# A change to a kernel

A Trainium2 kernel in raw Bass. Each change is traced through the code before it is run; then its result is given, and at the end why.

## The inputs

From the reference program:

~~~python
D_MODEL = 1024
BATCH = 1
SEQ = 1024
DEPTH = 1
GRID_W = 64
CTX_LEN = 256
N_BRANCH = 4
D_A = D_MODEL // 2
SC_K = 3
D_NA = D_MODEL // 2
NA_HEADS = 8
NA_HD = D_NA // NA_HEADS
NA_KH = 8
NA_KW = 16
D_HY = D_MODEL // 2
HY_EMB = 33
HY_FH = 64
HY_SHIFT = 0.05
HY_FAST = 0.3
HY_SLOW = 1.5
HY_TARGET = 1e-2
D_CF = D_MODEL // 2
CF_K = 31
D_FF = ((8 * D_MODEL + 3 * 256 - 1) // (3 * 256)) * 256
EPS = 1e-6
OFF_A = 0
OFF_Q = OFF_A + 3 * D_A
OFF_K = OFF_Q + D_NA
OFF_V = OFF_K + D_NA
OFF_HY = OFF_V + D_NA
OFF_CF = OFF_HY + 3 * D_HY
OFF_G = OFF_CF + 2 * D_CF
N_IN = OFF_G + N_BRANCH * D_MODEL
kernel_name = 'hybrid_conv_na_hyena_conformer_dit_block'
_drawn_inputs = setup_inputs
def setup_inputs(seed: int = 0) -> dict:
    key = jax.random.key(seed)
    k = jax.random.split(key, 34)
    L = DEPTH
    def nrm(i, shape, scale):
        return jax.random.normal(k[i], shape, jnp.float32) * scale
    return {
        'x': nrm(0, (BATCH, SEQ, D_MODEL), 1.0),
        'c': nrm(1, (BATCH, D_MODEL), 1.0),
        'ctx': nrm(2, (BATCH, CTX_LEN, D_MODEL), 1.0),
        'c_ctx': nrm(3, (D_MODEL,), 1.0),
        'w_mod': nrm(4, (L, D_MODEL, 6 * D_MODEL), 0.5 * D_MODEL ** -0.5),
        'b_mod': nrm(5, (L, 6 * D_MODEL), 0.02),
        'g_norm1': 1.0 + nrm(6, (L, D_MODEL), 0.05),
        'g_norm2': 1.0 + nrm(7, (L, D_MODEL), 0.05),
        'w_in': nrm(8, (L, D_MODEL, N_IN), D_MODEL ** -0.5),
        'conv_a': nrm(9, (L, SC_K, D_A), SC_K ** -0.5),
        'w_a_out': nrm(10, (L, D_A, D_MODEL), D_A ** -0.5),
        'q_gain': 1.0 + nrm(11, (L, NA_HD), 0.05),
        'k_gain': 1.0 + nrm(12, (L, NA_HD), 0.05),
        'rpb': nrm(13, (L, NA_HEADS, 2 * NA_KH - 1, 2 * NA_KW - 1), 0.2),
        'w_na_out': nrm(14, (L, D_NA, D_MODEL), D_NA ** -0.5),
        'conv_h': nrm(15, (L, SC_K, 3 * D_HY), SC_K ** -0.5),
        'filt_w1': nrm(16, (L, HY_EMB, HY_FH), HY_EMB ** -0.5),
        'filt_b1': nrm(17, (L, HY_FH), 0.1),
        'filt_w2': nrm(18, (L, HY_FH, HY_FH), HY_FH ** -0.5),
        'filt_b2': nrm(19, (L, HY_FH), 0.1),
        'filt_w3': nrm(20, (L, HY_FH, HY_FH), HY_FH ** -0.5),
        'filt_b3': nrm(21, (L, HY_FH), 0.1),
        'filt_w4': nrm(22, (L, HY_FH, 2 * D_HY), 0.1 * HY_FH ** -0.5),
        'filt_freq': 1.0 + nrm(23, (L, HY_FH), 0.05),
        'hy_skip': nrm(24, (L, D_HY), 0.5),
        'w_h_out': nrm(25, (L, D_HY, D_MODEL), D_HY ** -0.5),
        'conv_d': nrm(26, (L, CF_K, D_CF), CF_K ** -0.5),
        'conv_d_b': nrm(27, (L, D_CF), 0.02),
        'ln_g': 1.0 + nrm(28, (L, D_CF), 0.05),
        'ln_b': nrm(29, (L, D_CF), 0.02),
        'w_d_out': nrm(30, (L, D_CF, D_MODEL), D_CF ** -0.5),
        'w_o': nrm(31, (L, D_MODEL, D_MODEL), D_MODEL ** -0.5),
        'w_ffn_in': nrm(32, (L, D_MODEL, 2 * D_FF), D_MODEL ** -0.5),
        'w_ffn_out': nrm(33, (L, D_FF, D_MODEL), D_FF ** -0.5),
    }
def setup_inputs(seed=0):
    import zlib
    import numpy as np
    out = dict(_drawn_inputs(seed))
    spreads = {}
    factors = {'ctx': 4.807,
     'g_norm2': 3.706,
     'q_gain': 8.0,
     'k_gain': 8.0,
     'rpb': 25.032,
     'filt_freq': 7.241,
     'conv_d_b': 8.0,
     'ln_g': 8.0,
     'ln_b': 23.1}
    for name, (base, spread) in spreads.items():
        noise = np.random.default_rng([zlib.crc32(name.encode()), seed]).standard_normal(out[name].shape)
        drawn = base * np.exp(spread * noise) if base else spread * noise
        out[name] = __import__('jax').numpy.asarray(drawn.astype(out[name].dtype))
    for name, factor in factors.items():
        out[name] = (out[name] * factor).astype(out[name].dtype)
    return out
~~~

## The kernel

This version passes the check below. Parts that the changes do not touch are left out, as marked.

~~~python
from contextlib import ExitStack, contextmanager
import numpy as np
import concourse.bass as bass
from concourse import mybir
F32 = mybir.dt.float32
F32R = mybir.dt.float32r
ALU = mybir.AluOpType
ACT = mybir.ActivationFunctionType
P = 128
T = 1024
C = 256
TC = T + C
D = 1024
KT = D // P
DB = 512
NB = DB // P
HALF = 512
HD = 64
HEADS = 8
GRID = 64
ROWS = T // GRID
WIN_H, WIN_W = 8, 16
NROW = 10
LOC = NROW * GRID
KEYS = LOC + C
XR = 18
# ... lines 27 to 35 left out
CK_IN = CK_KDFT + 2 * KT
N_CF, N_HY, N_A, N_QKV, N_G = 2 * NB, 3 * NB, 3 * NB, 3 * NB, NBR * KT
S_HY = N_CF
S_A = S_HY + N_HY
S_QKV = S_A + N_A
S_G = S_QKV + N_QKV
N_STRIP = S_G + N_G
CK_UDFT = CK_IN + N_STRIP
CK_IDFT = CK_UDFT + 2 * KT
CK_Y = CK_IDFT + 2 * KT
CK_WO = CK_Y + NBR * NB
CK_FFN = CK_WO + KT
# ... lines 48 to 55 left out
                  ("bmod", 6 * KT), ("c", 2 * KT), ("fb", 3), ("freq", 1), ("eps", 1)):
    VEC[_name] = _at
    _at += _n
NVEC = _at
# ... lines 60 to 66 stand in the diff
    def mark(self, ins):
        self.n += 1
        ins.then_inc(self.sem, 1)
    def wait(self):
        self.eng.wait_ge(self.sem, self.base + self.n)
    def done(self, ins):
        self.mark(ins)
        self.wait()
# ... lines 75 to 80 left out
            assert self.n == per, self.n
        self.base, self.n = start + count * per, 0
def layer_program(nc, w, wmod, xc, vec, mats, filt, win, gat, masks, out):
# ... lines 84 to 91 stand in the diff
        def sb(name, shape, dt=F32):
            return ctx.enter_context(nc.sbuf_tensor(name, shape, dt))
        def sem(name):
            return ctx.enter_context(nc.semaphore(name))
# ... lines 96 to 115 left out
        def at(name, kb, shape, dt=F32):
            size = int(np.prod(shape[1:])) * 4
            off = int(kb * KB)
            assert off + size <= room, (name, off + size, room)
            return nc.alloc_sbuf_tensor_at(name, shape, dt, offset=floor + off)
# ... lines 121 to 125 left out
        c_hi = at("c_hi", 96, [P, KT, C], F32R)
        c_lo = at("c_lo", 104, [P, KT, C], F32R)
# ... lines 128 to 134 left out
        xs = at("xs", 184, [P, 2, TC])
        rstd = at("rstd", 194, [P, TC])
# ... lines 137 to 141 left out
        f_h = at("f_h", 53, [64, T])
        eo = at("eo", 57, [P, 2, 2, DB])
        win_sb = at("win_sb", 65, [P, KT, DB])
# ... lines 145 to 154 stand in the diff
        q_v = at("q_v", 147, [P, TC])
        lsq = at("lsq", 96, [P, NB, T])
        l_r = at("l_r", 120, [P, T])
        l_v = at("l_v", 124, [P, T])
        l_t = at("l_t", 128, [P, T])
        u_f = at("u_f", 185, [P, NB, T])
# ... lines 161 to 178 stand in the diff
        ps_lo = at("ps_lo", 80, [P, KT, DB], F32R)
        k_sb = at("k_sb", 96, [P, 2, 2, DB])
        pw = at("pw", 136, [P, 2, 4, DB])
# ... lines 182 to 199 left out
        ht = at("ht", 160, [P, 4, HALF])
# ... lines 201 to 204 left out
        ps = ctx.enter_context(nc.psum_tensor("ps", [P, 8 * HALF], F32))
        def bank(b, n=1, width=None):
            return ps[:, b * HALF:b * HALF + (width or n * HALF)]
# ... lines 208 to 238 left out
        s_ev = sem("s_ev")
# ... lines 240 to 243 left out
        s_cvst = sem("s_cvst")
        s_cacc = sem("s_cacc")
        s_cev = sem("s_cev")
        s_qsq = sem("s_qsq")
        s_qones = sem("s_qones")
# ... lines 249 to 256 stand in the diff
        s_mfree = sem("s_mfree")
        s_modev = sem("s_modev")
        s_conv = sem("s_conv")
        s_l1 = sem("s_l1")
        s_lx = sem("s_lx")
        s_lsq = sem("s_lsq")
# ... lines 263 to 266 left out
        s_lz = sem("s_lz")
        s_zst = sem("s_zst")
        s_uld = sem("s_uld")
# ... lines 270 to 276 stand in the diff
        s_attr = sem("s_attr")
        s_anm = sem("s_anm")
        s_aexp = sem("s_aexp")
# ... lines 280 to 286 left out
        s_azst = sem("s_azst")
# ... lines 288 to 329 left out
        def row(t, i):
            return t[bass.ds(i, 1)].rearrange("o p t -> (o p) t")
# ... lines 332 to 335 left out
        def _(sp):
            def mod_chunk(n, slot):
                sp.dma_start(mraw[:, slot, :], wmod[n]).then_inc(s_mraw[slot], 16)
            sp.dma_start(f_sb[:, :], filt).then_inc(s_filt, 16)
            for k in range(KT):
                if k >= 2:
                    sp.wait_ge(s_ss, k - 1)
                sp.dma_start(xs[:, k % 2, :], xc[k]).then_inc(s_xs[k % 2], 16)
                for j in range(2):
                    if k >= 1:
                        sp.wait_ge(s_mused, 2 * k + j - 1)
                    mod_chunk(2 * k + j, j)
                if k == 4:
                    sp.dma_start(win_sb[:, :, :], win).then_inc(s_win, 16)
            def main_chunks(i, first=False):
                for j in range(4):
                    if not first:
                        sp.wait_ge(s_split, 4 * i + j - 3)
                    sp.dma_start(raw[:, j, :], w[4 * i + j]).then_inc(s_raw[j], 16)
            main_chunks(0, first=True)
            n_k = CK_IN // 4
            n_m = 32 // 4
            with sp.Fori(1, n_k) as i:
                main_chunks(i)
            main_chunks(n_k)
            for m in range(4):
                if m < 2:
                    sp.wait_ge(s_mused, 2 * KT)
                else:
                    sp.wait_ge(s_mfree, m - 1)
                mod_chunk(2 * KT + m, m % 2)
            with sp.Fori(n_k + 1, n_k + n_m) as i:
                main_chunks(i)
                for j in range(4):
                    m = 4 * (i - n_k) + j
                    sp.wait_ge(s_mfree, m - 1)
                    mod_chunk(2 * KT + m, j % 2)
# ... lines 373 to 401 stand in the diff
            with sp.Fori(CK_UDFT // 4 + 1, N_CHUNK // 4) as i:
                main_chunks(i)
            for d in range(KT):
                sp.wait_ge(s_foev, 2 * KT + d + 1)
                sp.dma_start(out[d], x1[:, d, :]).then_inc(s_out, 16)
            sp.wait_ge(s_out, 16 * KT)
        @block.gpsimd
        def _(pool):
            def split(i, first=False):
                for j in range(4):
# ... lines 412 to 415 left out
                    nc.gpsimd.tensor_tensor(gate0[:, 1:2], gate0[:, 0:1], gate0[:, 0:1], ALU.add)
                    nc.gpsimd.tensor_scalar(whi[:, j % 2, :], raw[:, j, :], 1.0, 0.0, ALU.mult,
                                            ALU.add).then_inc(s_hi, 1)
# ... lines 419 to 427 left out
        def _(pe):
            def chunk_in(n):
                pe.wait_ge(s_split, n + 1)
            def mm3(o, slot, k, hi, lo, start, stop):
                a, b = whi[:, slot, k * P:(k + 1) * P], wlo[:, slot, k * P:(k + 1) * P]
                nc.tensor.matmul(o, a, hi, start=start, stop=False)
                nc.tensor.matmul(o, a, lo, start=False, stop=False)
                return nc.tensor.matmul(o, b, hi, start=False, stop=stop)
            def strip(slot, b0, hi, lo, ks=KT, k0=0, sk=0, last=None):
                for half in range(2):
                    for k in range(ks):
                        t = slice(half * HALF, (half + 1) * HALF)
                        mm = mm3(bank(b0 + half), slot, sk + k, hi[:, k0 + k, t], lo[:, k0 + k, t],
# ... lines 441 to 490 left out
            def kdft(i, first=False):
                for j in range(2):
                    q = 2 * i + j
                    if not first:
                        pe.wait_ge(s_ev, q - 1)
# ... lines 496 to 505 left out
            def in_strip(n, j):
                chunk_in(CK_IN + n)
                pe.wait_ge(s_ev, n + KT - 1)
# ... lines 509 to 515 left out
            def q_ones(t):
                pe.wait_ge(s_qsq, t + 1)
                if t >= NB:
                    pe.wait_ge(s_cev, t - NB + 1)
# ... lines 520 to 522 left out
                for half in range(2):
                    mm = nc.tensor.matmul(bank(6 + half), heads, q_t[:, half * HALF:(half + 1) * HALF],
                                          start=True, stop=True)
                if t >= NB:
                    mm = nc.tensor.matmul(bank(4 + t % 2)[:, C:2 * C], heads, q_t[:, T:TC], start=True, stop=True)
                mm.then_inc(s_qones, 1)
            for t in range(N_QKV):
                n, j = S_QKV + t, t % 2
                if t == 0:
                    pe.wait_ge(s_modev, 1)
                if t >= NB:
                    chunk_in(CK_IN + n)
                    if t >= NB + 2:
                        pe.wait_ge(s_cev, t - NB - 1)
# ... lines 537 to 539 left out
                    for k in range(KT):
                        mm = mm3(bank(4 + j, width=C), j, k, c_hi[:, k, :], c_lo[:, k, :], k == 0, k == KT - 1)
# ... lines 542 to 547 left out
            pe.wait_ge(s_cev, 2 * NB)
            pe.wait_ge(s_ev, KT + S_G)
            def gate_half(hp, it):
                m, half = 8 * hp + it // 2, it % 2
                t = slice(half * HALF, (half + 1) * HALF)
                if half == 0:
                    chunk_in(CK_IN + S_G + m)
                pe.wait_ge(s_ev, KT + S_G + 16 * hp + it - 1)
                for k in range(KT):
                    mm = mm3(bank(half), it // 2 % 2, k, h_hi[:, k, t], h_lo[:, k, t], k == 0, k == KT - 1)
# ... lines 558 to 563 stand in the diff
                for t in range(2):
                    mm = nc.tensor.transpose(ps[:, 6 * HALF + t * P:6 * HALF + (t + 1) * P],
                                             a_vc[:, t * P:(t + 1) * P], ident)
# ... lines 567 to 582 stand in the diff
                else:
                    pe.wait_ge(s_aeva, 16 * hp + it)
                    pe.wait_ge(s_aevd, 16 * hp + it)
                pe.wait_ge(s_aexp, 16 * hp + it + 1)
                for b in range(7):
                    mm = nc.tensor.transpose(ps[:, 4 * HALF + b * P:4 * HALF + (b + 1) * P],
                                             a_s[:, it % 2, b * P:(b + 1) * P], ident)
                mm.then_inc(s_at, 1)
            def values(hp, it):
                e, rp = divmod(it, 8)
                pe.wait_ge(s_aeva, 16 * hp + it + 1)
                pe.wait_ge(s_aevd, 16 * hp + it + 1)
                if it >= 2:
# ... lines 596 to 602 stand in the diff
            with pe.Fori(0, NB) as hp:
                for it in range(16):
                    if it < 15:
# ... lines 606 to 618 left out
                for rp in range(8):
                    mm = nc.tensor.transpose(ps[:, 4 * HALF + rp * P:4 * HALF + (rp + 1) * P], a_o[:, rp, :], ident)
# ... lines 621 to 623 left out
            for half in range(2):
                for c in range(NB):
                    mm = nc.tensor.matmul(bank(4 + half), ones, cfo[:, c, half * HALF:(half + 1) * HALF],
# ... lines 627 to 629 left out
            pe.wait_ge(s_ev, KT + S_G + 2 * N_G)
# ... lines 631 to 636 left out
            for c in range(NB):
                pe.wait_ge(s_lsq, c + 1)
                for half in range(2):
                    mm = nc.tensor.matmul(bank(6 + half), ones, lsq[:, c, half * HALF:(half + 1) * HALF],
# ... lines 641 to 733 left out
            base, done = CK_FFN, 0
            for g, gn in enumerate(FGROUPS):
                def hidden(i, first=False):
                    chunk_in(base + 2 * i)
                    if not first:
                        pe.wait_ge(s_sil, done + i)
# ... lines 740 to 749 left out
                    if not first:
                        pe.wait_ge(s_up, done + i)
# ... lines 752 to 758 left out
                pe.wait_ge(s_glo, done)
# ... lines 760 to 774 left out
        def _(act):
            own = Steps(act, s_act)
            def func(o, i, f, **kw):
                return nc.scalar.activation(o, i, f, **kw)
            def copy(o, i):
                return func(o, i, ACT.Identity)
# ... lines 781 to 798 left out
            for t in range(KT):
                act.wait_ge(s_eo, t + 1)
                copy(e_hi[:, t, :], eo[:, t % 2, 0, :])
                copy(o_hi[:, t, :], eo[:, t % 2, 1, :]).then_inc(s_eohi, 1)
            act.wait_ge(s_nv, 1)
            rsqrt(rstd[:, :], bank(0, width=TC), D).then_inc(s_r0, 1)
# ... lines 805 to 809 left out
            for k in range(KT):
                act.wait_ge(s_ht, k + 1)
                func(h_hi[:, k, :], xs[:, k % 2, 0:T], ACT.Identity, bias=mod[:, k, 0:1])
                func(c_hi[:, k, :], xs[:, k % 2, T:TC], ACT.Identity, bias=mod[:, k, 1:2]).then_inc(s_hh, 1)
# ... lines 814 to 816 left out
            for q in range(KT):
# ... lines 818 to 820 left out
                copy(ksp[:, :, :], bank(2 * (q % 2), 2)).then_inc(s_ev, 1)
                act.wait_ge(s_ev, q + 1)
                if q == 0:
                    act.wait_ge(s_ny, 1)
                    own.done(copy(ksp[0:1, 1, :], bank(4)[0:1, :]))
                act.dma_start(kspec[q], ksp[:, :, :]).then_inc(s_kst, 16)
            def strip_out(n, dst, f=ACT.Identity):
                act.wait_ge(s_used, CK_IN + n + 1)
                func(dst, bank(2 * (n % 2), 2), f).then_inc(s_ev, 1)
            for c in range(NB):
                if c >= 2:
                    act.wait_ge(s_cfm, c - 1)
                strip_out(2 * c, st[:, 2 * c % 4, 1:T + 1])
                strip_out(2 * c + 1, st[:, (2 * c + 1) % 4, 1:T + 1], ACT.Sigmoid)
            for g in range(2 * NB):
# ... lines 836 to 839 left out
                for j in range(3):
                    strip_out(S_HY + 3 * g + j, st[:, 3 * (g % 2) + j, 1:T + 1])
                act.wait_ge(s_grpout, g + 1)
                if g < NB:
                    act.dma_start(x0_d[g], cvo[:, 0, :]).then_inc(s_cvst, 16)
                    act.dma_start(u_d[g], cvo[:, 1, :]).then_inc(s_cvst, 16)
# ... lines 846 to 860 stand in the diff
                    if t >= 2:
                        act.wait_ge(s_qn, t - 1)
                    r1 = rsqrt(q_r[:, 0:T], bank(6, 2), HD)
# ... lines 864 to 881 stand in the diff
                if half:
                    act.wait_ge(s_used, CK_IN + S_G + m + 1)
                else:
# ... lines 885 to 887 left out
                func(gst[:, slot, half * HALF:(half + 1) * HALF], bank(half), ACT.Sigmoid).then_inc(s_ev, 1)
                if half:
                    act.wait_ge(s_ev, KT + S_G + 16 * hp + it + 1)
                    act.dma_start(row(gate_d, m), gst[:, slot, :]).then_inc(s_gst[slot], 16)
            def exps(hp, it):
                act.wait_ge(s_anm, 16 * hp + it + 1)
                s = it % 2
                func(a_s[:, s, :], a_s[:, s, :], ACT.Exp, bias=st_nm[:, s:s + 1],
                     accum_out=st_l[:, s:s + 1]).then_inc(s_aexp, 1)
            def evacuate(hp, it):
# ... lines 898 to 900 left out
                copy(a_pt[:, it % 2, 0:HALF], bank(4)).then_inc(s_aeva, 1)
            with act.Fori(0, NB) as hp:
                for it in range(16):
                    if it < 15:
                        gate_out(hp, it)
                    if it == 1:
                        act.wait_ge(s_avt, hp + 1)
                        copy(a_vt[:, :, :], bank(4, width=10 * P)).then_inc(s_avev, 1)
# ... lines 909 to 914 left out
                copy(a_o[:, :, :], bank(4, 2)).then_inc(s_azev, 1)
                act.wait_ge(s_azev, hp + 1)
                act.dma_start(row(z_d[Z_NA], hp), a_o.rearrange("p r c -> p (r c)")).then_inc(s_azst, 16)
                for j in range(2):
                    act.wait_ge(s_gst[j], 64 * hp + 64)
            for c in range(NB):
                act.wait_ge(s_lx, c + 1)
                func(lsq[:, c, :], cfo[:, c, :], ACT.Square).then_inc(s_lsq, 1)
            for t in range(KT):
                act.wait_ge(s_ut, t + 1)
                copy(u_hi[:, t, :], bank(t % 4)).then_inc(s_uhi, 1)
            act.wait_ge(s_lf, 1)
            rsqrt(l_r[:, :], bank(6, 2), DB).then_inc(s_lr, 1)
            for c in range(NB):
# ... lines 929 to 932 left out
                act.dma_start(z_d[Z_CF, c], cfo[:, c, :]).then_inc(s_zst, 16)
# ... lines 934 to 939 left out
            for q in range(KT):
                act.wait_ge(s_pr, q + 1)
                copy(pr_hi[:, q, :], pw[:, q % 2, 0, :])
                copy(ps_hi[:, q, :], pw[:, q % 2, 2, :]).then_inc(s_prhi, 1)
# ... lines 944 to 948 left out
            def z_high(b):
                act.wait_ge(s_zld, 16 * (b + 1))
                copy(z_hi[b % 2][:, :, :], zraw[:, :, :]).then_inc(s_zhi, 1)
# ... lines 952 to 958 left out
            for t in range(KT):
# ... lines 960 to 962 left out
                copy(y_t[:, t % 2, :], bank(t % 2)).then_inc(s_idev, 1)
# ... lines 964 to 973 left out
            for n in range(NBR * KT):
# ... lines 975 to 986 left out
                if b == NBR - 1:
                    act.wait_ge(s_mg, d + 1)
                    copy(m_hi[:, d, :], mrg[:, d, :]).then_inc(s_mhi, 1)
# ... lines 990 to 1006 left out
            for g, gn in enumerate(FGROUPS):
                for i in range(gn):
# ... lines 1009 to 1013 left out
                    copy(g_hi[:, i, :], gm[:, :]).then_inc(s_ghi, 1)
# ... lines 1015 to 1017 left out
        def _(dve):
            own = Steps(dve, s_dve)
            tt, ts, stt = nc.vector.tensor_tensor, nc.vector.tensor_scalar, nc.vector.scalar_tensor_tensor
            def low(o, x, hi):
                return tt(o, x, hi.bitcast(F32), ALU.subtract)
# ... lines 1023 to 1033 left out
            tt(f_w4[:, 1, :], w4[:, 0:DB], w4[:, DB:2 * DB], ALU.subtract).then_inc(s_w4, 1)
# ... lines 1035 to 1038 left out
            tt(cs[:, :], csg[:, :], vcol("c", 0, 2 * KT), ALU.mult).then_inc(s_cs, 1)
# ... lines 1040 to 1053 left out
            def eo_low(t):
                dve.wait_ge(s_eohi, t + 1)
                low(e_lo[:, t, :], eo[:, t % 2, 0, :], e_hi[:, t, :])
                low(o_lo[:, t, :], eo[:, t % 2, 1, :], o_hi[:, t, :]).then_inc(s_eolo, 1)
                dve.wait_ge(s_eolo, t + 1)
            for t in range(KT):
                for part in range(2):
                    dve.wait_ge(s_eomm, 2 * t + part + 1)
                    tt(eo[:, t % 2, part, :], bank(4 + part), win_sb[:, t, :], ALU.mult).then_inc(s_eoev, 1)
# ... lines 1063 to 1072 left out
            def mod_out(a, b):
                for s in range(2):
                    ins = tt(mod[:, a:b, s], ps[:, 6 * HALF + 2 * a + s:6 * HALF + 2 * b:2], vcol("bmod", a, b - a), ALU.add)
# ... lines 1076 to 1083 left out
            mean_eps(nv[:, :], bank(0, width=TC), D).then_inc(s_nv, 1)
# ... lines 1085 to 1087 left out
            def h_low(k):
                dve.wait_ge(s_hh, k + 1)
                low_shift(h_lo[:, k, :], xs[:, k % 2, 0:T], mod[:, k, 0:1], h_hi[:, k, :])
                low_shift(c_lo[:, k, :], xs[:, k % 2, T:TC], mod[:, k, 1:2], c_hi[:, k, :]).then_inc(s_hlo, 1)
                dve.wait_ge(s_hlo, k + 1)
            for k in range(KT):
                dve.wait_ge(s_xs[k % 2], 16 * (KT // 2 + k // 2 + 1))
                for s, t in ((0, slice(0, T)), (1, slice(T, TC))):
                    ins = stt(out=xs[:, k % 2, t], in0=xs[:, k % 2, t], scalar=aff[:, k, s:s + 1], in1=rstd[:, t],
                              op0=ALU.mult, op1=ALU.mult)
                ins.then_inc(s_ht, 1)
# ... lines 1099 to 1105 left out
            nc.vector.memset(st[:, :, 0:1], 0.0)
            own.done(nc.vector.memset(st[:, :, T + 1:T + 2], 0.0))
            def mod_part(n):
# ... lines 1109 to 1111 left out
                tt(mprod.rearrange("p (k f) -> p k f", k=KT), wv, by_k, ALU.mult).then_inc(s_mfree, 1)
# ... lines 1113 to 1115 left out
                nc.vector.tensor_reduce(macc[:, n % 2, :], mprod.rearrange("p (k f) -> p f k", k=KT),
                                        mybir.AxisListType.X, ALU.add).then_inc(s_macc, 1)
                dve.wait_ge(s_macc, n + 1)
            dve.wait_ge(s_kst, 16 * KT)
            for c in range(NB):
                mod_part(2 * c)
                mod_part(2 * c + 1)
                dve.wait_ge(s_ev, KT + 2 * c + 2)
                tt(cfm[:, c, edge:edge + T], st[:, 2 * c % 4, 1:T + 1], st[:, (2 * c + 1) % 4, 1:T + 1],
                   ALU.mult).then_inc(s_cfm, 1)
            def conv3(o, slot, name, n, first, ready):
                dve.wait_ge(s_ev, ready)
                own.done(ts(o, st[:, slot, 0:T], vcol(name, first), None, ALU.mult))
                own.done(stt(out=o, in0=st[:, slot, 1:T + 1], scalar=vcol(name, n + first), in1=o, op0=ALU.mult, op1=ALU.add))
                own.done(stt(out=o, in0=st[:, slot, 2:T + 2], scalar=vcol(name, 2 * n + first), in1=o, op0=ALU.mult, op1=ALU.add))
            for g in range(2 * NB):
# ... lines 1132 to 1135 left out
                if g:
                    dve.wait_ge(s_cvst, 16 * (2 * g if g <= NB else NB + g))
                if g < NB:
                    for j in range(3):
                        conv3(cvo[:, j, :], s0 + j, "chy", 3 * NB, j * NB + g, ready + j)
                    tt(cvo[:, 1, :], cvo[:, 1, :], cvo[:, 2, :], ALU.mult).then_inc(s_grpout, 1)
                else:
                    dve.wait_ge(s_ev, ready + 2)
                    own.done(tt(st[:, s0 + 2, 1:T + 1], st[:, s0 + 2, 1:T + 1], st[:, s0, 1:T + 1], ALU.mult))
                    conv3(cvo[:, 0, :], s0 + 2, "ca", NB, g - NB, ready + 2)
# ... lines 1146 to 1151 stand in the diff
                gain = qg8[:, :] if t < NB else vcol("kg")
                n = T if t < NB else TC
                dve.wait_ge(s_ev, KT + S_QKV + t + 1)
                ins = tt(q_t[:, 0:T], x, x, ALU.mult)
                if t >= NB:
# ... lines 1157 to 1162 stand in the diff
                    ins = mean_eps(q_v[:, T:TC], bank(4 + t % 2)[:, C:2 * C], HD)
                ins.then_inc(s_qfree, 1)
                dve.wait_ge(s_qfree, t + 1)
                dve.wait_ge(s_qr, t + 1)
                refine(q_r[:, 0:n], q_v[:, 0:n], q_t[:, 0:n])
                ins = stt(out=x, in0=x, scalar=gain, in1=q_r[:, 0:T], op0=ALU.mult, op1=ALU.mult)
                if t >= NB:
# ... lines 1170 to 1177 stand in the diff
                wj = v_sb[:, bass.ds(VEC["cd"] + NB * j + hp, 1)]
                if j == 0:
                    own.mark(ts(o, x, wj, v_sb[:, bass.ds(VEC["cdb"] + hp, 1)], ALU.mult, ALU.add))
                elif j < CFK - 1:
                    own.mark(stt(out=o, in0=x, scalar=wj, in1=o, op0=ALU.mult, op1=ALU.add))
                else:
                    stt(out=o, in0=x, scalar=wj, in1=o, op0=ALU.mult, op1=ALU.add).then_inc(s_conv, 1)
            def heads_out(hp, it):
                e, rp = divmod(it, 8)
                s = it % 2
                dve.wait_ge(s_apv, 16 * hp + it + 1)
                ts(a_o[:, rp, e * HD:(e + 1) * HD], bank(6 + s)[:, 0:HD], st_r[:, s:s + 1], None,
                   ALU.mult).then_inc(s_ao, 1)
            def weights_out(hp, it):
                s = it % 2
                dve.wait_ge(s_at, 16 * hp + it + 1)
                if it >= 2:
                    dve.wait_ge(s_apv, 16 * hp + it - 1)
                nc.vector.tensor_copy(a_pt[:, s, HALF:KEYS], bank(5, width=KEYS - HALF)).then_inc(s_aevd, 1)
# ... lines 1197 to 1209 stand in the diff
                        dve.wait_ge(s_at, 16 * hp + it - 1)
                    tap(hp, 2 * it)
                    nc.vector.tensor_tensor_reduce(a_s[:, s, :], bank(2, width=KEYS), a_b[:, :], 1.0, NEG, ALU.add,
                                                   ALU.max, st_m[:, s:s + 1]).then_inc(s_attr, 1)
                    dve.wait_ge(s_attr, 16 * hp + it + 1)
# ... lines 1215 to 1221 left out
                    own.wait()
# ... lines 1223 to 1226 left out
                own.wait()
                heads_out(hp, 15)
            dve.wait_ge(s_l1, 1)
            for c in range(NB):
                stt(out=cfo[:, c, :], in0=bank(4, 2), scalar=-1.0 / DB, in1=cfo[:, c, :], op0=ALU.mult,
                    op1=ALU.add).then_inc(s_lx, 1)
            for t in range(KT):
                dve.wait_ge(s_uhi, t + 1)
                low(u_lo[:, t, :], bank(t % 4), u_hi[:, t, :]).then_inc(s_ulo, 1)
# ... lines 1236 to 1241 left out
            for c in range(NB):
                tt(cfo[:, c, :], cfo[:, c, :], l_r[:, :], ALU.mult).then_inc(s_ly, 1)
            def pr_low(q):
                dve.wait_ge(s_prhi, q + 1)
                low(pr_lo[:, q, :], pw[:, q % 2, 0, :], pr_hi[:, q, :])
                low(ps_lo[:, q, :], pw[:, q % 2, 2, :], ps_hi[:, q, :]).then_inc(s_prlo, 1)
                dve.wait_ge(s_prlo, q + 1)
            dve.wait_ge(s_zst, 16 * NB)
            for q in range(KT):
# ... lines 1251 to 1254 left out
                dve.wait_ge(s_used, CK_UDFT + 2 * q + 1)
                own.done(tt(pw[:, s, 0, :], uc, kc, ALU.mult))
                own.done(tt(pw[:, s, 2, :], uc, ks, ALU.mult))
                dve.wait_ge(s_used, CK_UDFT + 2 * q + 2)
# ... lines 1259 to 1271 left out
            def z_low(b):
                dve.wait_ge(s_zhi, b + 1)
                low(z_lo[b % 2][:, :, :], zraw[:, :, :], z_hi[b % 2][:, :, :]).then_inc(s_zlo, 1)
            dve.wait_ge(s_x0, 16)
            for t in range(KT):
# ... lines 1277 to 1281 left out
                for c in range(NB):
                    ins = stt(out=y_w[:, s, c, :], in0=u_f[:, c, tsl], scalar=vcol("skip", c),
                              in1=bank(4 + s)[:, c * P:(c + 1) * P], op0=ALU.mult, op1=ALU.add)
                own.done(ins)
                tt(y_w[:, s, :, :], y_w[:, s, :, :], x0_f[:, :, tsl], ALU.mult).then_inc(s_idz, 1)
                if t == 2:
                    z_low(0)
            for n in range(NBR * KT):
# ... lines 1290 to 1296 left out
                if b == 0:
                    tt(mrg[:, d, :], bank(b0, 2), gt[:, n % 4, :], ALU.mult).then_inc(s_yev, 1)
                    dve.wait_ge(s_yev, n + 1)
                else:
                    tt(yt[:, :], bank(b0, 2), gt[:, n % 4, :], ALU.mult).then_inc(s_yev, 1)
                    dve.wait_ge(s_yev, n + 1)
                    own.done(tt(mrg[:, d, :], mrg[:, d, :], yt[:, :], ALU.add))
                if b == NBR - 1:
                    nc.vector.tensor_copy(st_m[:, 0:1], vcol("eps")).then_inc(s_mg, 1)
                    if d:
                        dve.wait_ge(s_mhi, d)
                        low(m_lo[:, d - 1, :], mrg[:, d - 1, :], m_hi[:, d - 1, :]).then_inc(s_mlo, 1)
# ... lines 1309 to 1311 left out
            low(m_lo[:, KT - 1, :], mrg[:, KT - 1, :], m_hi[:, KT - 1, :]).then_inc(s_mlo, 1)
# ... lines 1313 to 1315 left out
            for d in range(KT):
                dve.wait_ge(s_used, CK_WO + d + 1)
                stt(out=x1[:, d, :], in0=bank(2 * (d % 2), 2), scalar=mod[:, 2 * KT + d, 0:1], in1=x1[:, d, :],
                    op0=ALU.mult, op1=ALU.add).then_inc(s_woev, 1)
            dve.wait_ge(s_one2, KT)
            for half in range(2):
                mean_eps(v2[:, half * HALF:(half + 1) * HALF], bank(4 + half), D).then_inc(s_v2, 1)
# ... lines 1323 to 1343 left out
            for g, gn in enumerate(FGROUPS):
                for i in range(gn):
# ... lines 1346 to 1349 left out
                    tt(gm[:, :], bank(2, 2), sg[:, :], ALU.mult).then_inc(s_up, 1)
                    dve.wait_ge(s_up, m + 1)
                    dve.wait_ge(s_ghi, m + 1)
                    low(g_lo[:, i, :], gm[:, :], g_hi[:, i, :]).then_inc(s_glo, 1)
# ... lines 1354 to 1356 left out
                for d in range(KT):
                    dve.wait_ge(s_used, base + d + 1)
                    stt(out=x1[:, d, :], in0=bank(4 + 2 * (d % 2), 2), scalar=mod[:, 5 * KT + d, 0:1],
                        in1=x1[:, d, :], op0=ALU.mult, op1=ALU.add).then_inc(s_foev, 1)
# ... lines 1361 to 1428 left out
    for n, rp in enumerate(MASKS):
# ... lines 1430 to 1436 left out
def kernel(x, c, ctx, c_ctx, w_mod, b_mod, g_norm1, g_norm2, w_in, conv_a, w_a_out, q_gain, k_gain, rpb,
# ... lines 1438 to 1457 left out
    gat, masks = _bias_tables(a(rpb)[0])
# ... lines 1459 to 1472 left out
~~~

## The check

Each version is built for the chip and then run in the instruction-level simulator with its race detector on. The run must end, and the outputs must be finite and agree with the reference within bounds. A version can fail by a data race, a semaphore race, a deadlock, NaN or inf, wrong values, a read of memory that it has not written, or a refusal by the build. The simulator fills memory that was never written with NaN and refuses most reads of bytes that still belong to an earlier tile.

## Change 1, to the kernel above

~~~diff
--- before.py
+++ after.py
@@ -60,7 +60,8 @@
 M_ID, M_ONE, M_HEAD, M_ALT = range(4)
 def window_start(rp):
     return min(max(2 * rp - WIN_H // 2, 0), ROWS - NROW)
-MASKS = (0, 1, 2, ROWS // 2 - 2, ROWS // 2 - 1)
+MASKS = (0, 2, ROWS // 2 - 1)
+MASK_OF = {0: 0, 1: 0, 2: 1, ROWS // 2 - 2: 2, ROWS // 2 - 1: 2}
 class Steps:
     def __init__(self, eng, sem):
         self.eng, self.sem, self.base, self.n = eng, sem, 0, 0
@@ -84,8 +85,10 @@
     kspec = nc.dram_tensor("kspec", (KT, P, 2, DB), F32, kind="Internal").ap()
     x0_d = nc.dram_tensor("x0_d", (NB, P, T), F32, kind="Internal").ap()
     u_d = nc.dram_tensor("u_d", (NB, P, T), F32, kind="Internal").ap()
-    qkv_d = nc.dram_tensor("qkv_d", (3 * NB, P, T), F32, kind="Internal").ap()
-    kvc_d = nc.dram_tensor("kvc_d", (2 * NB, P, C), F32, kind="Internal").ap()
+    q_d = [nc.dram_tensor(f"q_{n}_d", (NB, P, T), F32, kind="Internal").ap() for n in ("hi", "lo")]
+    k_d = [nc.dram_tensor(f"k_{n}_d", (NB, P, TC), F32, kind="Internal").ap() for n in ("hi", "lo")]
+    v_d = nc.dram_tensor("v_d", (NB, P, T), F32, kind="Internal").ap()
+    vc_d = nc.dram_tensor("vc_d", (NB, P, C), F32, kind="Internal").ap()
     gate_d = nc.dram_tensor("gate_d", (NBR * KT, P, T), F32, kind="Internal").ap()
     z_d = nc.dram_tensor("z_d", (NBR, NB, P, T), F32, kind="Internal").ap()
     with ExitStack() as ctx:
@@ -145,10 +148,11 @@
         nv = at("nv", 82, [P, TC])
         nt = at("nt", 88, [P, TC])
         cfm = at("cfm", 120, [P, NB, T + CFK - 1])
-        cfo = at("cfo", 137, [P, NB, T])
+        cfo = at("cfo", 136.5, [P, NB, T])
         st = at("st", 153, [P, 6, T + 8])
         cvo = at("cvo", 178, [P, 3, T])
-        sqt = at("sqt", 190, [P, 2, T])
+        n_hi = at("n_hi", 178, [P, 2, TC], F32R)
+        n_lo = at("n_lo", 188, [P, 2, TC], F32R)
         cst = at("cst", 198, [P, 4, C])
         q_t = at("q_t", 137, [P, TC])
         q_r = at("q_r", 142, [P, TC])
@@ -161,18 +165,18 @@
         u_hi = at("u_hi", 153, [P, KT, DB], F32R)
         u_lo = at("u_lo", 169, [P, KT, DB], F32R)
         a_m = at("a_m", 96, [P, len(MASKS), LOC])
-        a_vt = at("a_vt", 109, [P, 10, P])
-        a_b = at("a_b", 114, [P, KEYS])
-        gst = at("gst", 153, [P, 2, T])
-        a_q = at("a_q", 162, [P, T])
-        a_k = at("a_k", 166, [P, T])
-        a_v = at("a_v", 170, [P, T])
-        a_kc = at("a_kc", 174, [P, C])
-        a_vc = at("a_vc", 175, [P, C])
-        a_g = [at("a_g0", 176, [P, XR * GRID]), at("a_g1", 198.5, [P, XR * GRID])]
-        a_s = at("a_s", 180.5, [P, 2, KEYS])
-        a_pt = at("a_pt", 187.5, [P, 2, KEYS])
-        a_o = at("a_o", 194.5, [P, ROWS // 2, P])
+        a_vt = at("a_vt", 103.5, [P, 10, P])
+        a_o = at("a_o", 115.5, [P, ROWS // 2, P])
+        a_pt = at("a_pt", 108.5, [P, 2, KEYS])
+        gst = at("gst", 152.5, [P, 2, T])
+        a_q = [at(f"a_q{e}", 160.5 + 4 * e, [P, T], F32R) for e in range(2)]
+        a_k = [at(f"a_k{e}", 168.5 + 5 * e, [P, TC], F32R) for e in range(2)]
+        a_kl = at("a_kl", 178.5, [P, TC], F32R)
+        a_v = at("a_v", 164.5, [P, T])
+        a_vc = at("a_vc", 173.5, [P, C])
+        a_g = [at(f"a_g{e}", 183.5 + 4.5 * e, [P, XR * GRID]) for e in range(2)]
+        a_s = at("a_s", 192.5, [P, 2, KEYS])
+        a_b = at("a_b", 199.5, [P, KEYS])
         pr_hi = at("pr_hi", 32, [P, KT, DB], F32R)
         pr_lo = at("pr_lo", 48, [P, KT, DB], F32R)
         ps_hi = at("ps_hi", 64, [P, KT, DB], F32R)
@@ -249,8 +253,10 @@
         s_qr = sem("s_qr")
         s_qfree = sem("s_qfree")
         s_qn = sem("s_qn")
-        s_qst = [sem(f"s_qst{i}") for i in range(6)]
-        s_cst = [sem(f"s_cst{i}") for i in range(4)]
+        s_nh = sem("s_nh")
+        s_nl = sem("s_nl")
+        s_nst = [sem(f"s_nst{i}") for i in range(2)]
+        s_vst = sem("s_vst")
         s_gst = [sem(f"s_gst{i}") for i in range(2)]
         s_gh = sem("s_gh")
         s_macc = sem("s_macc")
@@ -270,7 +276,8 @@
         s_ut = sem("s_ut")
         s_uhi = sem("s_uhi")
         s_ulo = sem("s_ulo")
-        s_ald = sem("s_ald")
+        s_hld = [sem(f"s_hld{i}") for i in range(2)]
+        s_vld = sem("s_vld")
         s_avt = sem("s_avt")
         s_avev = sem("s_avev")
         s_as = sem("s_as")
@@ -373,29 +380,41 @@
             n_g = (CK_IN + S_G) // 4
             with sp.Fori(n_k + n_m, n_g + 1) as i:
                 main_chunks(i)
-            for i in range(6):
-                sp.wait_ge(s_qst[i], 32)
-            for i in range(4):
-                sp.wait_ge(s_cst[i], 32)
+            for i in range(2):
+                sp.wait_ge(s_nst[i], 32 * NB)
+            sp.wait_ge(s_vst, 32 * NB)
             sp.wait_ge(s_cvst, 16 * 3 * NB)
             sp.dma_start(a_m[:, :, :], masks).then_inc(s_azst, 16)
-            def heads_in(hp):
-                sp.dma_start(a_q[:, :], row(qkv_d, hp)).then_inc(s_ald, 16)
-                sp.dma_start(a_k[:, :], row(qkv_d, NB + hp)).then_inc(s_ald, 16)
-                sp.dma_start(a_v[:, :], row(qkv_d, 2 * NB + hp)).then_inc(s_ald, 16)
-                sp.dma_start(a_kc[:, :], row(kvc_d, hp)).then_inc(s_ald, 16)
-                sp.dma_start(a_vc[:, :], row(kvc_d, NB + hp)).then_inc(s_ald, 16)
-                for e in range(2):
-                    sp.dma_start(a_g[e][:, :], row(gat, 2 * hp + e)).then_inc(s_ald, 16)
-            heads_in(0)
+            def rows64(dram, i, e):
+                return row(dram, i)[e * HD:(e + 1) * HD, :]
+            def head_in(hp, e):
+                own, other = slice(e * HD, (e + 1) * HD), slice((1 - e) * HD, (2 - e) * HD)
+                sp.dma_start(a_q[e][own, :].bitcast(F32), rows64(q_d[0], hp, e)).then_inc(s_hld[e], 16)
+                sp.dma_start(a_q[e][other, :].bitcast(F32), rows64(q_d[1], hp, e)).then_inc(s_hld[e], 16)
+                sp.dma_start(a_k[e][own, :].bitcast(F32), rows64(k_d[0], hp, e)).then_inc(s_hld[e], 16)
+                sp.dma_start(a_k[e][other, :].bitcast(F32), rows64(k_d[0], hp, e)).then_inc(s_hld[e], 16)
+                sp.dma_start(a_kl[own, :].bitcast(F32), rows64(k_d[1], hp, e)).then_inc(s_hld[e], 16)
+                sp.dma_start(a_g[e][:, :], row(gat, 2 * hp + e)).then_inc(s_hld[e], 16)
+            def values_load(hp):
+                sp.dma_start(a_v[:, :], row(v_d, hp)).then_inc(s_vld, 16)
+                sp.dma_start(a_vc[:, :], row(vc_d, hp)).then_inc(s_vld, 16)
+            head_in(0, 0)
+            values_load(0)
+            sp.wait_ge(s_avt, 1)
+            head_in(0, 1)
             main_chunks(n_g + 1)
-            main_chunks(n_g + 2)
             with sp.Fori(1, NB) as hp:
+                sp.wait_ge(s_as, 16 * hp - 8)
+                sp.wait_ge(s_attr, 16 * hp - 8)
+                head_in(hp, 0)
+                main_chunks(n_g + 2 * hp)
                 sp.wait_ge(s_as, 16 * hp)
                 sp.wait_ge(s_attr, 16 * hp)
-                heads_in(hp)
+                values_load(hp)
+                sp.wait_ge(s_avt, hp + 1)
+                head_in(hp, 1)
                 main_chunks(n_g + 2 * hp + 1)
-                main_chunks(n_g + 2 * hp + 2)
+            main_chunks(CK_UDFT // 4)
             sp.wait_ge(s_azst, 16 * (NB + 1))
             sp.wait_ge(s_apv, 16 * NB)
             sp.dma_start(u_f[:, :, :], u_d.rearrange("c p t -> p c t")).then_inc(s_uld, 16)
@@ -558,6 +577,7 @@
                 mm.then_inc(s_used if half else s_gh, 1)
             def values_in(hp):
                 pe.wait_ge(s_ev, KT + S_G + 16 * hp + 1)
+                pe.wait_ge(s_vld, 32 * (hp + 1))
                 for t in range(8):
                     nc.tensor.transpose(ps[:, 4 * HALF + t * P:4 * HALF + (t + 1) * P],
                                         a_v[:, t * P:(t + 1) * P], ident)
@@ -567,16 +587,18 @@
                 mm.then_inc(s_avt, 1)
             def scores(hp, it):
                 e, rp = divmod(it, 8)
-                if it == 0:
-                    pe.wait_ge(s_ald, 112 * (hp + 1))
-                else:
+                if rp == 0:
+                    pe.wait_ge(s_hld[e], 96 * (hp + 1))
+                if it:
                     pe.wait_ge(s_attr, 16 * hp + it)
                 hs = slice(e * HD, (e + 1) * HD)
-                q = a_q[hs, rp * P:(rp + 1) * P]
+                q = slice(rp * P, (rp + 1) * P)
                 k0 = window_start(rp) * GRID
-                nc.tensor.matmul(bank(2), q, a_k[hs, k0:k0 + HALF], start=True, stop=True)
-                nc.tensor.matmul(bank(3)[:, 0:P], q, a_k[hs, k0 + HALF:k0 + LOC], start=True, stop=True)
-                nc.tensor.matmul(bank(3)[:, P:P + C], q, a_kc[hs, :], start=True, stop=True).then_inc(s_as, 1)
+                for o, keys in ((bank(2)[:, 0:C], slice(T, TC)), (bank(2)[:, C:HALF], slice(k0, k0 + HALF - C)),
+                                (bank(3)[:, 0:KEYS - HALF], slice(k0 + HALF - C, k0 + LOC))):
+                    nc.tensor.matmul(o, a_q[e][:, q], a_k[e][:, keys], start=True, stop=False)
+                    mm = nc.tensor.matmul(o, a_q[e][hs, q], a_kl[hs, keys], start=False, stop=True)
+                mm.then_inc(s_as, 1)
             def turn(hp, it):
                 if it == 0:
                     pe.wait_ge(s_avev, hp + 1)
@@ -596,7 +618,7 @@
                     pe.wait_ge(s_ao, 16 * hp + it - 1)
                 v0 = window_start(rp) // 2
                 for b in range(7):
-                    tile = v0 + b if b < 5 else 8 + b - 5
+                    tile = 8 + b if b < 2 else v0 + b - 2
                     mm = nc.tensor.matmul(bank(6 + it % 2)[:, 0:HD], a_pt[:, it % 2, b * P:(b + 1) * P],
                                           a_vt[:, tile, e * HD:(e + 1) * HD], start=b == 0, stop=b == 6)
                 mm.then_inc(s_apv, 1)
@@ -846,15 +868,16 @@
                 else:
                     act.dma_start(z_d[Z_A, g - NB], cvo[:, 0, :]).then_inc(s_cvst, 16)
             act.wait_ge(s_kst, 16 * KT)
+            act.wait_ge(s_cvst, 16 * 3 * NB)
             for t in range(N_QKV):
                 if t >= 6:
-                    act.wait_ge(s_qst[t % 6], 16)
+                    act.wait_ge(s_nl, t - 5)
                 strip_out(S_QKV + t, st[:, t % 6, 0:T])
                 if t >= NB:
                     u = (t - NB) % 4
                     act.wait_ge(s_cacc, t - NB + 1)
                     if t >= 2 * NB:
-                        act.wait_ge(s_cst[u], 16)
+                        act.wait_ge(s_nl, t - NB + 1)
                     copy(cst[:, u, :], bank(4 + t % 2, width=C)).then_inc(s_cev, 1)
                 if 1 <= t <= 2 * NB:
                     act.wait_ge(s_qfree, t)
@@ -864,18 +887,28 @@
                     if t - 1 >= NB:
                         r1 = rsqrt(q_r[:, T:TC], bank(4 + (t - 1) % 2)[:, C:2 * C], HD)
                     r1.then_inc(s_qr, 1)
-                for o in ([t - 2] if 0 <= t - 2 < 2 * NB else []) + ([t] if t >= 2 * NB else []):
-                    if o < 2 * NB:
-                        act.wait_ge(s_qn, o + 1)
-                    else:
-                        act.wait_ge(s_ev, KT + S_QKV + o + 1)
-                        act.wait_ge(s_cev, o - NB + 1)
-                    act.dma_start(qkv_d[o], st[:, o % 6, 0:T]).then_inc(s_qst[o % 6], 16)
+                o = t - 2
+                if 0 <= o < 2 * NB:
+                    act.wait_ge(s_qn, o + 1)
+                    if o >= 2:
+                        act.wait_ge(s_nst[o % 2], 32 * (o // 2))
+                    ins = copy(n_hi[:, o % 2, 0:T], st[:, o % 6, 0:T])
                     if o >= NB:
-                        act.dma_start(kvc_d[o - NB], cst[:, (o - NB) % 4, :]).then_inc(s_cst[(o - NB) % 4], 16)
-            for j in range(2):
-                act.wait_ge(s_qst[j], 32)
-                act.wait_ge(s_qst[2 + j], 32)
+                        ins = copy(n_hi[:, o % 2, T:TC], cst[:, (o - NB) % 4, :])
+                    ins.then_inc(s_nh, 1)
+                o = t - 3
+                if 0 <= o < 2 * NB:
+                    act.wait_ge(s_nl, o + 1)
+                    for part, n_p in enumerate((n_hi, n_lo)):
+                        if o < NB:
+                            act.dma_start(q_d[part][o], n_p[:, o % 2, 0:T].bitcast(F32)).then_inc(s_nst[o % 2], 16)
+                        else:
+                            act.dma_start(k_d[part][o - NB], n_p[:, o % 2, :].bitcast(F32)).then_inc(s_nst[o % 2], 16)
+                if t >= 2 * NB:
+                    act.wait_ge(s_ev, KT + S_QKV + t + 1)
+                    act.wait_ge(s_cev, t - NB + 1)
+                    act.dma_start(v_d[t - 2 * NB], st[:, t % 6, 0:T]).then_inc(s_vst, 16)
+                    act.dma_start(vc_d[t - 2 * NB], cst[:, (t - NB) % 4, :]).then_inc(s_vst, 16)
             def gate_out(hp, it):
                 m, half = 8 * hp + it // 2, it % 2
                 slot = it // 2 % 2
@@ -1146,6 +1179,12 @@
                     tt(cvo[:, 0, :], cvo[:, 0, :], st[:, s0 + 1, 1:T + 1], ALU.mult).then_inc(s_grpout, 1)
             dve.wait_ge(s_mused, 6 * KT)
             mod_out(2 * KT, 6 * KT).then_inc(s_modev, 1)
+            def norm_low(t):
+                dve.wait_ge(s_nh, t + 1)
+                ins = low(n_lo[:, t % 2, 0:T], st[:, t % 6, 0:T], n_hi[:, t % 2, 0:T])
+                if t >= NB:
+                    ins = low(n_lo[:, t % 2, T:TC], cst[:, (t - NB) % 4, :], n_hi[:, t % 2, T:TC])
+                ins.then_inc(s_nl, 1)
             for t in range(2 * NB):
                 x = st[:, t % 6, 0:T]
                 kc = cst[:, (t - NB) % 4, :]
@@ -1157,6 +1196,8 @@
                     dve.wait_ge(s_cev, t - NB + 1)
                     ins = tt(q_t[:, T:TC], kc, kc, ALU.mult)
                 ins.then_inc(s_qsq, 1)
+                if t >= 2:
+                    norm_low(t - 2)
                 dve.wait_ge(s_qones, t + 1)
                 ins = mean_eps(q_v[:, 0:T], bank(6, 2), HD)
                 if t >= NB:
@@ -1170,8 +1211,10 @@
                     ins = stt(out=kc, in0=kc, scalar=gain, in1=q_r[:, T:TC], op0=ALU.mult, op1=ALU.mult)
                 ins.then_inc(s_qn, 1)
                 dve.wait_ge(s_qn, t + 1)
-            own.done(nc.vector.memset(a_b[:, LOC:KEYS], 0.0))
+            norm_low(2 * NB - 2)
+            norm_low(2 * NB - 1)
             dve.wait_ge(s_azst, 16)
+            own.done(nc.vector.memset(a_b[:, 0:C], 0.0))
             def tap(hp, j):
                 o = cfo[:, bass.ds(hp, 1), :]
                 x = cfm[:, bass.ds(hp, 1), j:j + T]
@@ -1197,13 +1240,14 @@
                 dve.wait_ge(s_aexp, 16 * hp + it + 1)
                 own.mark(nc.vector.reciprocal(st_r[:, s:s + 1], st_l[:, s:s + 1]))
             with own.loop(NB, 30 + 16 + 10) as hp:
-                dve.wait_ge(s_ald, 112 * (hp + 1))
                 for it in range(16):
                     e, rp = divmod(it, 8)
                     s = it % 2
-                    if rp in MASKS:
+                    if rp == 0:
+                        dve.wait_ge(s_hld[e], 96 * (hp + 1))
+                    if rp in MASK_OF:
                         x = (window_start(rp) - 2 * rp + WIN_H) * GRID
-                        own.mark(tt(a_b[:, 0:LOC], a_g[e][:, x:x + LOC], a_m[:, MASKS.index(rp), :], ALU.add))
+                        own.mark(tt(a_b[:, C:KEYS], a_g[e][:, x:x + LOC], a_m[:, MASK_OF[rp], :], ALU.add))
                     own.wait()
                     dve.wait_ge(s_as, 16 * hp + it + 1)
                     if it >= 2:
~~~

### Trace

1. The diff in order.
- `MASKS` shrinks to 3 and `MASK_OF` is added.
- DRAM `qkv_d`/`kvc_d` become `q_d`, `k_d`, `v_d`, `vc_d`.
- `cfo` moves to 136.5, `n_hi`/`n_lo` replace `sqt`, and the attention tiles are laid out anew.
- Semaphores: `s_nh`, `s_nl`, `s_nst`, `s_vst`, `s_hld`, `s_vld` replace `s_qst`, `s_cst`, `s_ald`.
- SP: `head_in`, `values_load`, and a new chunk order.
- PE: `values_in` wait, `scores` in F32R with context keys first, and the tile index in `values`.
- ACT: qkv loop with high parts, later stores, and the final `s_qst` waits removed.
- DVE: `norm_low`, moved memset of `a_b[:, 0:C]`, and per-head `s_hld` waits.

2. Masks. `window_start` is 0,0,0,2,4,6,6,6. Rows 0 to 3 all have key window start 0, so rp 0 and 1 share local rows 0..7. rp 2 (starts 0,1 against 0) equals rp 3, 4, 5. rp 6 and 7 start at row 8 against 6, local 2..9 both. `MASK_OF` has five entries, twice per hp: 10 marks, matching `30 + 16 + 10`. Largest `a_g` slice: 512+640 = 1152 = 18*64. Holds.

3. Layout in KiB.
- `a_m` 96–103.5, `a_vt` –108.5, `a_pt` –115.5, `a_o` –119.5.
- `cfm` ends at byte 122880+16864 = 139744; `cfo` starts at 139776 and ends at 152.5.
- `gst` –160.5, `a_q0` –164.5, `a_q1` –168.5, `a_k0` –173.5, `a_k1` –178.5, `a_kl` –183.5, `a_g0` –188, `a_g1` –192.5, `a_s` –199.5, `a_b` –203. The old top was 203 too.
- Deliberate overlaps: `a_v` on `a_q1`, `a_vc` on `a_k1`.
- qkv phase: `n_hi` 178–188, `n_lo` 188–198, `cst` 198–202; `st` ends at 177.19.

4. Does `n_hi` overwrite `cvo` still being stored? ACT now has `act.wait_ge(s_cvst, 16 * 3 * NB)` = 192; stores are 4*2+4 = 12, times 16 = 192. `n_lo` follows through `s_nh`. Closed.

5. The qkv loop by hand, ACT trip t.
- t=2: waits `s_qn` 1, copies o=0, `s_nh` 1. DVE trip 2 squares, then `norm_low(0)` gives `s_nl` 1.
- t=3: o=0 stored after `s_nl` 1.
- t=4: o=2 waits `s_nst[0]` 32, both stores issued at t=3; no later store shares that count yet.
- t=6: `s_nl` 1 frees slot 0.
- t=8: `s_nl` 3, then 5 for `cst` 0; `norm_low(4)` runs in DVE trip 6, whose `s_nh` 5 came at ACT t=6.
- t=9: `s_nl` 6, DVE trip 7, needing `s_nh` 6 from t=7.
- t=10: `s_nl` 7, after the DVE loop, with `s_nh` 7 from t=8; it then stores o=7 after `s_nl` 8.
- t=11: `s_nl` 8, `s_nh` 8 from t=9.
No cycle. Totals: each `s_nst` gets 4*2*16 = 128 = `32 * NB`; `s_vst` 4*2*16 = 128.

6. The waits on `s_qst` before the gates are gone. `gst` covers `st` slots 0 and 1 up to 160.5 (slot 2 begins at 161.06). The last readers are `norm_low(6)` and `(7)`; ACT waited for `s_nl` 8 at t=10. V stores use slots 2–5. Closed.

7. The memset `a_b[:, 0:C]` lies at 199.5–200.5, over `cst`. DVE waits `s_azst` 16 first, the mask load issued only after `s_vst` and `s_nst` are full. The mask load over `c_hi` is behind the same chain through `s_cacc`.

8. Loads. `head_in` makes six DMAs, 96; `values_load` two, 32. `head_in(hp, 0)` waits `s_as` and `s_attr` at 16hp-8, exactly head 0's eight trips, so `a_q0`, `a_k0`, `a_g0` are free. `a_kl` is split by partition halves: the load writes 0–63 while head 1 reads 64–127. `values_load(hp)` waits for 16hp on both, so `a_q1` and `a_k1` are read out; `head_in(hp, 1)` waits `s_avt` hp+1, after PE read `a_v` and `a_vc`. Each wait implies that the earlier round of that semaphore was reached, so increments do not mix.

9. Chunks. Groups: n_g+1; then for hp=1..3 n_g+2hp and n_g+2hp+1, ending at n_g+7; then `CK_UDFT // 4` = n_g+8. None lost. Deadlock? `s_avt` hp+1 needs the first gate half of hp, in group n_g+2hp, already sent. `s_as` 16hp needs only gates 8hp-8..8hp-1, sent earlier. For hp=0, group n_g precedes the wait. No cycle shows.

10. `scores(hp, 0)` has no `s_attr` wait, and `s_hld[0]` now implies only 16hp-8, where `s_ald` implied 16hp. Could PE write banks 2 and 3 while DVE still reads the scores of trip 15? PE's own queue carries `turn` for trip 15 of hp-1 with `pe.wait_ge(s_aexp, 16 * hp + it + 1)`; that exponential follows `s_anm` and `s_attr`. The body ends with transposes of `a_o` before the next trip, so this wait lies ahead of the write. Closed.

11. Score math. `a_q[e]` holds q_hi on own partitions and q_lo on the other; `a_k[e]` has k_hi on both; K=128 gives hi·hi+lo·hi, then `a_q[e][hs]` with `a_kl[hs]` adds hi·lo. Widths 256+256 and 384. The second `start=True` in bank 2 follows a finished group; the Trainium skill's PSUM page says it clears bits, not data. Columns: context 0..255, local after; bias and `tile = 8 + b if b < 2 else v0 + b - 2` agree.

12. Operands. DMAs between `n_hi`/`n_lo`, DRAM and `a_q`/`a_k` bitcast to F32 on the F32R side, so no cast on an HWDGE queue, which the Trainium skill's DMA page forbids. Values were rounded by the F32R writes. Whether the builder accepts a DMA as producer of F32R operands is not shown. Hidden uses of `sqt` cannot be judged.

13. Later phases. `lsq` overlaps `a_vt` and `a_pt`, but DVE's last `heads_out` waits `s_apv` 64 ahead of `s_lx`. `u_f` over `a_g`, `a_s`, `a_b` loads after `s_apv` 64.

14. Forecast: a pass. The riskiest access is the write of banks 2 and 3 by `scores(hp, 0)`, closed by the `s_aexp` wait in `turn`; the remaining doubt is the builder's view of F32R data arriving by DMA.

Verdict before the run: it passes the check (chance of passing: 80 in 100).

### Result

The version passed the check.

## Why change 1 passed

A near version failed with a data race:

~~~text
RaceCondition: Single-core race (core 0)
WRITE(lsq_85) without proper synchronization with prior op READ(a_o_94) that updates s_azst to 80, but this WRITE only waited on s_azst >= 64. The prior op is SDMA packets on HWDGE queue of Activation (qActDynamicHW) engines 0,1,2,3,4,5,6,7,8,9,10,11,12,13,14,15 (#89 on engine 0).
[cut]
~~~

From that version to this one:

~~~diff
--- before.py
+++ after.py
@@ -167,6 +167,6 @@
         a_m = at("a_m", 96, [P, len(MASKS), LOC])
         a_vt = at("a_vt", 103.5, [P, 10, P])
-        a_o = at("a_o", 108.5, [P, ROWS // 2, P])
-        a_pt = at("a_pt", 112.5, [P, 2, KEYS])
+        a_o = at("a_o", 115.5, [P, ROWS // 2, P])
+        a_pt = at("a_pt", 108.5, [P, 2, KEYS])
         gst = at("gst", 152.5, [P, 2, T])
         a_q = [at(f"a_q{e}", 160.5 + 4 * e, [P, T], F32R) for e in range(2)]
~~~

The easiest place to break was the new home of `a_o`. After the last head pair, ACT issues the store `act.dma_start(row(z_d[Z_NA], hp), ...).then_inc(s_azst, 16)`, and soon afterwards writes `lsq`. `lsq = at("lsq", 96, [P, NB, T])` is 16 KiB, so it covers 96–112.

In the near version `a_o` sat at 108.5–112.5, so 3.5 KiB were shared. The mask load and four stores bring `s_azst` to 80. The message says the write of `lsq` had waited only for 64, so the fourth store could still be reading `a_o`.

Here `a_o = at("a_o", 115.5, ...)` covers 115.5–119.5, clear of `lsq` and just below `cfm` and `l_r` at 120. `a_pt` takes 108.5–115.5 and does overlap `lsq`, but no DMA reads it. Its last reader is the PE in `values(3, 15)`. DVE's `dve.wait_ge(s_apv, 16 * hp + it + 1)` reaches 64 in `heads_out(3, 15)` before DVE raises `s_lx`, which ACT awaits before writing `lsq`.

In the kernel before the change `a_o` was at 194.5–198.5, under `u_f` (185–201), and there `sp.wait_ge(s_azst, 16 * (NB + 1))` protected it.

The rule comes from the message and the code. The Trainium skill's DMA page agrees: only the full completion count shows that a DMA has finished.

On a chip. No chip run of this version is shown, and a pass in the simulator leaves that open.

The trace in hindsight. The forecast was right. Steps 3 and 13 carry the outcome: step 3 places `a_o` up to 119.5, and step 13 closes `a_pt` under `lsq` with `s_apv` 64. The trace never asked what orders the last `a_o` store against a later writer, which is where the near version fell. Step 13 also leaves `a_m` (96–103.5) out of the tiles under `lsq`; its DVE readers precede `s_lx`.



Step 10 rests on left-out lines for the place of `turn(hp, 15)` in the PE loop. The pass settles the doubts of step 12 for the build and simulator: the F32R operands that arrive here by DMA from the Internal DRAM tensors `q_d` and `k_d` are accepted, and nothing hidden still needs `sqt`.

To carry over. When tiles are laid out anew, list for each tile that a DMA reads the later tiles over its bytes, and check that each first writer is ordered after the last store, as by a wait, its own or another engine's, for the full count, here 80 and not 64.
